# A change to a kernel

A Trainium2 kernel in raw Bass. Each change is traced through the code before it is run; then its result is given, and at the end why.

## The inputs

From the reference program:

~~~python
D_MODEL = 1024
BATCH = 1
SEQ = 1024
DEPTH = 1
M_WIDTH = D_MODEL
M_HEADS = 4
M_HEAD_DIM = M_WIDTH // M_HEADS
M_CHUNK = 128
CONV_WIDTH = 4
A_GROUPS = ((128, 1), (512, 4), (2048, 16))
N_GROUPS = 3
A_HEADS_PER_GROUP = 4
A_HEAD_DIM = 128
A_OUT_WIDTH = A_HEADS_PER_GROUP * A_HEAD_DIM
A_QKV_WIDTH = N_GROUPS * A_OUT_WIDTH
A_BLOCK = 128
ROPE_DIM = A_HEAD_DIM // 4
ROPE_THETA = 500000.0
NORM_EPS = 1e-6
NEG_INF = -1e30
IN_SPLITS = (M_WIDTH, M_WIDTH, M_WIDTH, M_WIDTH, M_WIDTH, 2 * M_HEADS, A_QKV_WIDTH, A_QKV_WIDTH, A_QKV_WIDTH, A_OUT_WIDTH, D_MODEL, D_MODEL)
IN_WIDTH = 5 * M_WIDTH + 2 * M_HEADS + 3 * A_QKV_WIDTH + A_OUT_WIDTH + 2 * D_MODEL
kernel_name = 'hybrid_mlstm_dilated_attn_block'
_drawn_inputs = setup_inputs
def setup_inputs(seed: int = 0) -> dict:
    key = jax.random.key(seed)
    ks = jax.random.split(key, 12)
    f32 = jnp.float32
    nrm = jax.random.normal
    x = nrm(ks[0], (BATCH, SEQ, D_MODEL), f32)
    pre_norm_w = 1.0 + 0.05 * nrm(ks[1], (DEPTH, D_MODEL), f32)
    w_in = nrm(ks[2], (DEPTH, D_MODEL, IN_WIDTH), f32) * D_MODEL ** -0.5
    b_if = jnp.concatenate([0.1 * nrm(ks[3], (DEPTH, M_HEADS), f32), jnp.linspace(3.0, 6.0, M_HEADS, dtype=f32)[None, :] + 0.1 * nrm(ks[4], (DEPTH, M_HEADS), f32)], axis=-1)
    conv_w = nrm(ks[5], (DEPTH, CONV_WIDTH, 2 * M_WIDTH), f32) * CONV_WIDTH ** -0.5
    conv_b = 0.01 * nrm(ks[6], (DEPTH, 2 * M_WIDTH), f32)
    m_norm_w = 1.0 + 0.05 * nrm(ks[7], (DEPTH, M_WIDTH), f32)
    w_proj_m = nrm(ks[8], (DEPTH, M_WIDTH, D_MODEL), f32) * M_WIDTH ** -0.5
    w_proj_a = nrm(ks[9], (DEPTH, A_OUT_WIDTH, D_MODEL), f32) * A_OUT_WIDTH ** -0.5
    w_out = nrm(ks[10], (DEPTH, D_MODEL, D_MODEL), f32) * D_MODEL ** -0.5
    post_norm_w = 1.0 + 0.05 * nrm(ks[11], (DEPTH, D_MODEL), f32)
    return {'x': x, 'pre_norm_w': pre_norm_w, 'w_in': w_in, 'b_if': b_if, 'conv_w': conv_w, 'conv_b': conv_b, 'm_norm_w': m_norm_w, 'w_proj_m': w_proj_m, 'w_proj_a': w_proj_a, 'w_out': w_out, 'post_norm_w': post_norm_w}
def setup_inputs(seed=0):
    import zlib
    import numpy as np
    out = dict(_drawn_inputs(seed))
    spreads = {}
    factors = {'conv_b': 8.0}
    for name, (base, spread) in spreads.items():
        noise = np.random.default_rng([zlib.crc32(name.encode()), seed]).standard_normal(out[name].shape)
        drawn = base * np.exp(spread * noise) if base else spread * noise
        out[name] = jnp.asarray(drawn.astype(out[name].dtype))
    for name, factor in factors.items():
        out[name] = (out[name] * factor).astype(out[name].dtype)
    return out
~~~

## The kernel

This version passes the check below. Parts that the changes do not touch are left out, as marked.

~~~python
from contextlib import ExitStack
import numpy as np
import concourse.bass as bass
from concourse import mybir
from concourse.alu_op_type import AluOpType as ALU
ACT = mybir.ActivationFunctionType
AX = mybir.AxisListType
F32 = mybir.dt.float32
F32R = mybir.dt.float32r
BF16 = mybir.dt.bfloat16
P = 128
DM = 1024
S = 1024
KT = DM // P
NT = S // P
MH, MD = 4, 256
AH, AD, NG = 4, 128, 3
# ... lines 18 to 36 left out
    def __init__(self, kind, form, head=0, part=0, tile=0, width=128):
        self.kind, self.form = kind, form
# ... lines 39 to 43 left out
    out = [Quantum("mconv", "T", h, part=p, tile=d) for p in range(2) for d in range(2)]
# ... lines 45 to 47 left out
def plan():
# ... lines 49 to 55 left out
    for name, count in (("att", AH), ("mlstm", MH)):
        for h in range(count):
# ... lines 58 to 62 left out
            at = 0
# ... lines 64 to 82 left out
def hybrid_kernel(nc, x, w_in, w_pm, w_pa, w_out, b_gate, conv_wt, conv_bt, pre_wt, m_wt, post_w,
                  c_ident, c_mask, c_tril, c_rope, out):
    quanta, slots = plan()
    NQ = len(quanta)
    index = {(q.kind, q.head, q.part, q.tile): i for i, q in enumerate(quanta)}
# ... lines 88 to 122 left out
    evac_no, post_no = {}, {}
    for i, q in enumerate(quanta):
        evac_no[i] = sum(z.kind in BY_ACT for z in quanta[:i + 1])
        post_no[i] = sum((z.kind in BY_DVE) + (z.kind == "y") for z in quanta[:i + 1])
    rope_no = {i: sum(z.kind in ("ka", "qa") for z in quanta[:i + 1]) for i in range(NQ)}
    conv_no = {i: sum(z.kind == "mconv" for z in quanta[:i + 1]) for i in range(NQ)}
    bank_no, keep_no = {}, {}
# ... lines 130 to 138 left out
    for kind, h, n, qs in slots:
# ... lines 140 to 143 left out
        if kind == "att":
            number(bank_no, ("score", h, n, 0))
            number(bank_no, ("score", h, n, 1))
        if kind == "fill" and n == 3:
            for a in range(4):
                for j2 in range(2):
                    number(bank_no, ("cols", a, j2))
            number(bank_no, ("decay",))
        for q in last_qs:
            if quanta[q].kind == "va":
                number(bank_no, ("vT", q, 0))
                number(bank_no, ("vT", q, 1))
        last_qs = qs
        if (kind == "mlstm" and h and n == 1) or (kind == "tail" and n == 1):
            hp = h - 1 if kind == "mlstm" else MH - 1
            for d in range(2):
                for j2 in range(2):
                    number(bank_no, ("hmT", hp, d, j2))
        if kind == "mlstm":
            number(bank_no, ("qk", h, n))
            if n < NT - 1:
                number(keep_no, ("k", h, n))
            if n:
                number(keep_no, ("A", h, n))
            number(bank_no, ("B", h, n))
            if n < NT - 1:
                number(bank_no, ("C", h, n, 0))
                number(bank_no, ("C", h, n, 1))
    ctx = ExitStack()
    with ctx:
        at0 = (nc.sbuf_base + 63) // 64 * 64
# ... lines 175 to 181 stand in the diff
            return nc.alloc_sbuf_tensor_at(name, shape, dt, offset=offset)
        hhi = at("hhi", [P, KT, S], F32R, A_H)
        hlo = at("hlo", [P, KT, S], F32R, A_H + KT * S * 4)
        raw = at("raw", [P, 2, KT, P], F32, A_W)
        whi = at("whi", [P, WSLOTS, KT, P], F32R, A_W + 2 * 4096)
        wlo = at("wlo", [P, WSLOTS, KT, P], F32R, A_W + (2 + WSLOTS) * 4096)
        ka_sb, va_sb, qa_sb, za_sb, mqk, mv_sb, mo_sb, mz_sb = [], [], [], [], [], [], [], []
        for i in range(2):
            b = A_D + i * SET
            ka_sb.append(at(f"ka{i}", [P, NG, S], F32, b))
            va_sb.append(at(f"va{i}", [P, NG, S], F32, b + NG * 4096))
            qa_sb.append(at(f"qa{i}", [P, NG, S], F32, b + 2 * NG * 4096))
            za_sb.append(at(f"za{i}", [P, S], F32, b + 3 * NG * 4096))
            mqk.append(at(f"mqk{i}", [P, 2, 2, S], F32, b))
            mo_sb.append(at(f"mo{i}", [P, NT, MD], F32, b + 16384))
            mv_sb.append(at(f"mv{i}", [P, NT, VE], F32, b + 24576))
            mz_sb.append(at(f"mz{i}", [P, 2, S], F32, b + SET - 8192))
        x_sb = at("x_sb", [P, NT, DM], F32, A_D)
        rows = [at(f"row{i}", [P, S], F32, A_D + SET + i * 4096) for i in range(10)]
        gm_sb = at("gm_sb", [P, KT, S], F32, A_D)
        ga_sb = at("ga_sb", [P, KT, S], F32, A_D + KT * 4096)
        mghi = at("mghi", [P, KT, S], F32R, A_D)
        mglo = at("mglo", [P, KT, S], F32R, A_D + KT * 4096)
        athi = at("athi", [P, AH, S], F32R, A_D + 2 * KT * 4096)
        atlo = at("atlo", [P, AH, S], F32R, A_D + 2 * KT * 4096 + AH * 4096)
        hmhi = at("hmhi", [P, KT, S], F32R, A_H)
        hmlo = at("hmlo", [P, KT, S], F32R, A_H + KT * S * 4)
        y_sb = at("y_sb", [P, NT, DM], F32, A_H)
        x2_sb = at("x2_sb", [P, NT, DM], F32, A_H + NT * DM * 4)
        pw_sb = at("pw_sb", [P, DM], F32, A_D + 2 * KT * 4096)
        pos = [A_E]
        def small(name, shape, dt, size=4):
            t = at(name, shape, dt, pos[0])
            pos[0] += (int(np.prod(shape[1:])) * size + 31) // 32 * 32
            return t
# ... lines 217 to 224 stand in the diff
        mlc = at("mlc", [NT, NG, P, 2], F32, A_E + 4096)
        lead = at("lead", [NT, 2, P], F32, A_E + 4096 + 3072)
        eg = at("eg", [NT, 3, NG, P], F32, A_E + 4096 + 4096)
        tmp = small("tmp", [P, S], F32)
        ident = small("ident", [P, P], F32)
        tril = small("tril", [P, P], F32)
        cols = small("cols", [P, 4, NT, MH], F32)
        decay = small("decay", [P, MH, NT], F32)
        cw = small("cw", [P, 16, 4], F32)
        cb = small("cb", [P, 16], F32)
# ... lines 235 to 265 stand in the diff
        bank = [ctx.enter_context(nc.psum_tensor(f"bank{i}", [P, 512], F32)) for i in range(3)]
        keep = ctx.enter_context(nc.psum_tensor("keep", [P, 512], F32))
        ht_bank = [proj[:, i // 2, i % 2 * 512:(i % 2 + 1) * 512] for i in range(4)] + [b[:] for b in bank] + [keep[:]]
        att_dram = nc.dram_tensor("att_spill", [AOUT, S], F32).ap()
        hm_dram = nc.dram_tensor("hm_spill", [DM, S], F32).ap()
        g_dram = nc.dram_tensor("g_spill", [MH, S], F32).ap()
        ml_dram = nc.dram_tensor("ml_spill", [AH, NG, S, 2], F32).ap()
        share_dram = nc.dram_tensor("share_spill", [AH, NG, S], F32).ap()
        def sem(name):
            return ctx.enter_context(nc.semaphore(name))
# ... lines 276 to 283 left out
        g_in = sem("g_in")
# ... lines 285 to 293 left out
        pe_bank = sem("pe_bank")
        pe_keep = sem("pe_keep")
        pe_pv = sem("pe_pv")
        hi_done = sem("hi_done")
        ht_hi = sem("ht_hi")
        evac = sem("evac")
        a_step = sem("a_step")
        x_sq = sem("x_sq")
        log_done = sem("log_done")
        dec_exp = sem("dec_exp")
        cols_exp = sem("cols_exp")
        p_exp = sem("p_exp")
        out_done = sem("out_done")
# ... lines 307 to 312 stand in the diff
        mg_hi = sem("mg_hi")
        v_step = sem("v_step")
        if_ready = sem("if_ready")
        x_ms = sem("x_ms")
        x_norm = sem("x_norm")
        bank_free = sem("bank_free")
        f_ready = sem("f_ready")
        rows_ready = sem("rows_ready")
        post = sem("post")
        rope_done = sem("rope_done")
        silu_done = sem("silu_done")
        max_done = sem("max_done")
# ... lines 325 to 330 stand in the diff
        chunk_ready = sem("chunk_ready")
        m_ms = sem("m_ms")
        m_norm = sem("m_norm")
        sum_done = sem("sum_done")
        mg_lo = sem("mg_lo")
        y_ms = sem("y_ms")
# ... lines 337 to 342 stand in the diff
        y_rs = sem("y_rs")
        block = ctx.enter_context(nc.Block())
        def tcol(t):
            return proj[:, t % 2, :]
        @block.sync
        def _(sp):
            for t in range(NT):
                if t == 1:
                    sp.dma_start(ident[:], c_ident).then_inc(start_in, 16)
                    sp.dma_start(prew[:], pre_wt).then_inc(start_in, 16)
                    sp.dma_start(ifw[:], w_in[:, C_IF:C_IF + 2 * MH].rearrange("(k p) c -> p k c", p=P)
                                 ).then_inc(start_in, 16)
                sp.dma_start(x_sb[:, t, :], x[t * P:(t + 1) * P, :]).then_inc(x_in[t], 16)
            for dst, src in ((bg, b_gate), (cw, conv_wt), (cb, conv_bt), (mw, m_wt), (tril, c_tril),
                             (mask_sb, c_mask), (rope_sb, c_rope)):
                into = dst[:].bitcast(mybir.dt.uint16) if dst is mask_sb else dst[:]
                sp.dma_start(into, src).then_inc(const_in, 16)
            def columns(q):
# ... lines 361 to 366 left out
                if z.kind == "mconv":
                    return w_in, (C_QM, C_KM)[p] + h * MD + t * P
                if z.kind in ("mv", "mo"):
                    return w_in, (C_VM if z.kind == "mv" else C_OM) + h * MD + p * P
                if z.kind == "mz":
                    return w_in, C_ZM + h * MD + t * P
# ... lines 373 to 401 left out
            for r, (what, i) in enumerate(loads):
                if r == 0:
                    continue
                if what == "w":
# ... lines 406 to 412 left out
                    for h in range(MH):
                        mark = index[("mo", h + 2, 0, 0)] if h < MH - 2 else (
                            index[("gate", 0, 0, 4)] if h == MH - 2 else FIRST_PA - 2)
                        if i == mark:
                            sp.wait_ge(bank_free, bank_no[("hmT", h, 1, 1)] + 1)
# ... lines 418 to 422 left out
                for h in range(MH):
                    if what == "w" and i == (index[("mconv", h + 1, 0, 0)] if h < MH - 1 else index[("gate", 0, 0, 0)]):
# ... lines 425 to 427 left out
                        if h == 1:
                            sp.wait_ge(att_done, AH)
# ... lines 430 to 445 left out
                if what == "w":
                    src, c = columns(i)
                    k = src.shape[0] // P
                    sp.dma_start(raw[:, slot, 0:k, :], src[:, c:c + P].rearrange("(k p) c -> p k c", p=P)
                                 ).then_inc(raw_in[slot], 16)
                else:
                    if what == "att":
                        sp.wait_ge(att_out, 16 * AH)
                        src = att_dram
                    else:
                        sp.wait_ge(hm_out, 16 * MH)
                        src = hm_dram
                    sp.dma_start(raw[:, slot, :, :].rearrange("p k c -> p (k c)"), src[i * P:(i + 1) * P, :]
                                 ).then_inc(raw_in[slot], 16)
            for t in range(NT):
# ... lines 461 to 466 stand in the diff
            else:
                slot = r % 2
                eng.wait_ge(raw_in[slot], 16 * (r // 2 + (1 if slot else 0)))
        def split_views(r):
            what, i = loads[r]
            src = raw[:, r % 2, :, :]
            if what == "w":
                k = AH if quanta[i].kind == "pa" else KT
                return src[:, 0:k, :], whi[:, wslot(i), 0:k, :], wlo[:, wslot(i), 0:k, :]
            flat = src.rearrange("p k c -> p (k c)")
            return (flat, athi[:, i, :], atlo[:, i, :]) if what == "att" else (flat, hmhi[:, i, :], hmlo[:, i, :])
        def split_target_wait(eng, r):
# ... lines 479 to 482 left out
            elif what == "att":
                eng.wait_ge(hm_out, 16 * MH)
# ... lines 485 to 487 left out
        def _(g):
            nc.gpsimd.memset(raw[:, 0, :, :], 0.0).then_inc(g_ready, 1)
            nc.gpsimd.memset(halfneg[:], -0.5).then_inc(g_ready, 1)
            def lo(r):
                src, hi, low = split_views(r)
                raw_wait(g, r)
                if by_pool(r):
                    g.wait_ge(hi_done, r + 1)
                    nc.gpsimd.tensor_tensor(low, src, hi.bitcast(F32), ALU.subtract).then_inc(lo_done, 1)
            g.wait_ge(g_ready, 2)
            for t in range(NT):
                g.wait_ge(x_ms, t + 1)
                nc.gpsimd.tensor_tensor(ssq[:, NT + t:NT + t + 1], ssq[:, t:t + 1], halfneg[:, 0:1], ALU.pow
                                        ).then_inc(x_rs, 1)
            for q in range(3):
                for r in splits_for[q]:
                    lo(r)
            for kind, h, n, qs in slots:
                if (kind == "mlstm" and h and n == 0) or (kind == "tail" and n == 0):
# ... lines 507 to 512 stand in the diff
            for i in range(NT // 2):
                g.wait_ge(y_ms, i + 1)
                nc.gpsimd.tensor_tensor(yrs[:, 2 * i:2 * i + 2], ysum[:, 2 * i:2 * i + 2], halfneg[:, 0:2], ALU.pow
                                        ).then_inc(y_rs, 1)
        @block.tensor
        def _(pe):
            fills = [0]
            def work(key):
                i = bank_no[key]
                assert i == fills[0]
                fills[0] += 1
                if i >= 3:
                    pe.wait_ge(bank_free, i - 2)
                return bank[i % 3]
            def quantum(q):
# ... lines 528 to 530 left out
                if q >= 2:
                    if quanta[q - 2].kind == "y":
                        pe.wait_ge(sq_done, MH * NT + 4 * (q - 1 - FIRST_Y))
                    if quanta[q - 2].kind in BY_DVE:
                        pe.wait_ge(post, post_no[q - 2])
                    else:
                        pe.wait_ge(evac, evac_no[q - 2])
                ws = wslot(q)
                slot = tcol(q)
                if z.form == "T":
                    mhi, mlo, k = hhi, hlo, KT
                    if z.kind == "pa":
                        mhi, mlo, k = athi, atlo, AH
                    if z.kind == "pm":
                        mhi, mlo = hmhi, hmlo
                    for kt in range(k):
                        for w, m in ((whi, mhi), (whi, mlo), (wlo, mhi)):
                            for half in range(2):
                                mm = pe.matmul(slot[:, half * 512:(half + 1) * 512], w[:, ws, kt, :],
# ... lines 550 to 552 left out
                else:
# ... lines 554 to 558 left out
                    for i in range(count):
                        t = first + i
                        for kt in range(KT):
# ... lines 562 to 565 left out
                            for s, w in ((shi, whi), (shi, wlo), (slo, whi)):
                                rhs = w[:, ws:ws + 2, kt, :] if z.width == 256 else w[:, ws, kt, :]
                                mm = pe.matmul(slot[:, i * z.width:(i + 1) * z.width],
# ... lines 569 to 571 left out
                        if z.kind == "y" and i == 1:
                            mm.then_inc(pe_ybank, 1)
                mm.then_inc(pe_quantum, 1)
            def gate_part(kt):
                for m in (hhi, hlo):
                    for half in range(2):
                        mm = pe.matmul(tcol(0)[:, half * 512:(half + 1) * 512], whi[:, wslot(0), kt, :],
                                       m[:, kt, half * 512:(half + 1) * 512],
                                       start=(kt == 0 and m is hhi), stop=(kt == KT - 1 and m is hlo))
                if kt == KT - 1:
                    mm.then_inc(pe_quantum, 1)
            def scores(h, n):
                pe.wait_ge(rope_done, rope_no[index[("qa", h, 0, NG - 1)]])
                for g in range(NG):
# ... lines 586 to 588 left out
                    mm = pe.matmul(b[:, place * P:(place + m) * P], qa_sb[h % 2][:, g, n * P:(n + 1) * P],
                                   ka_sb[h % 2][:, g, (n + 1 - m) * P:(n + 1) * P], start=True, stop=True)
                    if g:
                        mm.then_inc(pe_bank, 1)
            def probabilities(h, n):
# ... lines 594 to 596 left out
                for i in range(count):
                    mm = pe.transpose(b[:, i * P:(i + 1) * P], prob[:, n % 2, i * P:(i + 1) * P], ident[:])
                mm.then_inc(pe_bank, 1)
                b = work(("probT", h, n, 1))
                pe.transpose(b[:, 0:P], prob[:, n % 2, 4 * P:5 * P], ident[:]).then_inc(pe_bank, 1)
            def weigh(h, n):
                pe.wait_ge(bank_free, bank_no[("probT", h, n, 1)] + 1)
                if NT * h + n:
                    pe.wait_ge(out_done, NT * h + n)
                for g in range(NG):
                    m, place = key_tiles(g, n), places(n)[g]
                    for i in range(m):
                        k = n + 1 - m + i
                        mm = pe.matmul(keep[:, g * P:(g + 1) * P], va_sb[h % 2][:, g, k * P:(k + 1) * P],
                                       probT[:, n % 2, (place + i) * P:(place + i + 1) * P],
                                       start=(i == 0), stop=(i == m - 1))
                mm.then_inc(pe_pv, 1)
            def turn_values(q):
                z = quanta[q]
                pe.wait_ge(evac, evac_no[q])
                for j2 in range(2):
                    b = work(("vT", q, j2))
                    for i in range(4):
                        t = 4 * j2 + i
                        mm = pe.transpose(b[:, i * P:(i + 1) * P],
                                          ka_sb[z.head % 2][:, z.tile, t * P:(t + 1) * P], ident[:])
                    mm.then_inc(pe_bank, 1)
# ... lines 624 to 630 stand in the diff
            def chunk_start(h, j):
                qk = mqk[h % 2]
                pe.wait_ge(silu_done, conv_no[index[("mconv", h, 1, 1)]])
                if h == 0 and j == 0:
                    pe.wait_ge(out_done, AH * NT)
                tok = slice(j * P, (j + 1) * P)
                b = work(("qk", h, j))
                for d in range(2):
                    mm = pe.matmul(b[:, 0:P], qk[:, 1, d, tok], qk[:, 0, d, tok], start=(d == 0), stop=(d == 1))
                mm.then_inc(pe_bank, 1)
                if j < NT - 1:
                    keep_wait(keep_no[("k", h, j)])
# ... lines 643 to 672 stand in the diff
                    for j2 in range(2):
                        b = work(("hmT", h, d, j2))
                        for i in range(4):
                            mm = pe.transpose(b[:, i * P:(i + 1) * P],
                                              mo_sb[h % 2][:, 4 * j2 + i, d * P:(d + 1) * P], ident[:])
                        mm.then_inc(pe_bank, 1)
            pe.wait_ge(start_in, 16 * NSTART)
            for t in range(4):
                pe.wait_ge(x_norm, t + 1)
                for kt in range(KT):
                    mm = pe.transpose(ht_bank[kt][:, t * P:(t + 1) * P], x_sb[:, t, kt * P:(kt + 1) * P], ident[:])
                    if t == 3:
                        mm.then_inc(pe_bank, 1)
# ... lines 686 to 689 left out
            for freed, is_gate, kt in sorted(parts):
                pe.wait_ge(bank_free, freed + 1)
# ... lines 692 to 694 left out
                for i in range(4):
                    mm = pe.transpose(ht_bank[kt][:, i * P:(i + 1) * P],
                                      x_sb[:, 4 + i, kt * P:(kt + 1) * P], ident[:])
                mm.then_inc(pe_bank, 1)
            fills[0] = 2 * KT
            last_qs = []
            for kind, h, n, qs in slots:
# ... lines 702 to 709 left out
                if kind == "fill" and n == 3:
                    pe.wait_ge(rows_ready, 1)
                    for a, r in enumerate((rows[6], rows[0], rows[3], rows[2])):
                        for j2 in range(2):
                            b = work(("cols", a, j2))
                            for i in range(4):
                                j = 4 * j2 + i
                                mm = pe.transpose(b[:, i * P:(i + 1) * P], r[:, j * P:(j + 1) * P], ident[:])
                            mm.then_inc(pe_bank, 1)
                    pe.wait_ge(dec_exp, 1)
                    b = work(("decay",))
                    for hh in range(MH):
                        mm = pe.matmul(b[:, hh * NT:(hh + 1) * NT], spread(hh), srow[:, 5, :],
                                       start=True, stop=True)
                    mm.then_inc(pe_bank, 1)
# ... lines 725 to 735 left out
        def _(act):
            steps = [0]
            def step(ins):
                ins.then_inc(a_step, 1)
                steps[0] += 1
                act.wait_ge(a_step, steps[0])
            def hi(r):
                src, h, _ = split_views(r)
                raw_wait(act, r)
                split_target_wait(act, r)
                nc.scalar.activation(h, src, ACT.Copy).then_inc(hi_done, 1)
            def take(q):
# ... lines 748 to 769 left out
                elif z.kind == "mconv":
                    t = z.part * KT + z.head * 2 + z.tile
                    act.wait_ge(cw_ready, 1)
                    ins = nc.scalar.activation(mqk[s][:, z.part, z.tile, :], slot, ACT.Identity,
                                               bias=cb[:, t:t + 1], scale=cw[:, t, 3:4])
# ... lines 775 to 788 left out
                elif z.kind == "gate":
                    dst = (gm_sb, ga_sb)[z.part]
                    if z.part == 1 and z.tile == 0:
                        act.wait_ge(hm_out, 16 * (MH - 1))
                    ins = nc.scalar.activation(dst[:, z.tile, :], slot, ACT.Tanh, scale=0.5)
                ins.then_inc(evac, 1)
            def squares(q):
                act.wait_ge(sq_done, MH * NT + 4 * (q - FIRST_Y))
                for i in range(4):
# ... lines 798 to 802 left out
                    nc.scalar.activation(junk[:, 256 * i:256 * i + 256], tcol(q)[:, 256 * i:256 * i + 256],
                                         ACT.Square, accum_out=ysq[:, t, c:c + 1]).then_inc(sq_done, 1)
            def output(h, n):
                act.wait_ge(pe_pv, NT * h + n + 1)
# ... lines 807 to 809 left out
            def late(q):
                z = quanta[q]
                if z.kind == "mconv":
                    n = conv_no[q]
                    act.wait_ge(post, post_no[q])
                    if n > 1:
                        act.wait_ge(silu_done, n - 1)
                    nc.scalar.activation(tmp[:], mqk[z.head % 2][:, z.part, z.tile, :], ACT.Tanh,
                                         scale=(1.0, 16.0)[z.part]).then_inc(tanh_done, 1)
                if z.kind == "pm":
                    for i, half in enumerate((slice(0, 512), slice(512, 1024))):
                        act.wait_ge(sum_done, 2 * z.tile + i + 1)
                        nc.scalar.activation(mghi[:, z.tile, half], ga_sb[:, z.tile, half], ACT.Copy,
                                             scale=0.5).then_inc(mg_hi, 1)
            for t in range(NT):
# ... lines 825 to 829 left out
                if t == 4:
                    hi(0)
            act.wait_ge(start_in, 16 * NSTART)
            for i, (kt, n2) in enumerate(ht_order):
                act.wait_ge(pe_bank, n2 * KT + kt + 1)
                nc.scalar.activation(hhi[:, kt, n2 * 512:(n2 + 1) * 512], ht_bank[kt], ACT.Copy,
                                     scale=prew[:, kt:kt + 1]).then_inc(ht_hi, 1)
                if i in (10, 15):
                    for r in splits_for[i // 7]:
                        hi(r)
            waiting = []
            for kind, h, n, qs in slots:
# ... lines 842 to 844 left out
                if kind == "att":
                    act.wait_ge(max_done, NT * h + n + 1)
                    for g in range(NG):
                        p = prob[:, n % 2, places(n)[g] * P:(places(n)[g] + key_tiles(g, n)) * P]
                        nc.scalar.activation(p, p, ACT.Exp, bias=ml[:, h % 2, g, n, 0:1], scale=ASCALE,
                                             accum_out=ml[:, h % 2, g, n, 1:2]).then_inc(p_exp, 1)
                if n == 1 and ((kind == "att" and h) or (kind == "mlstm" and h == 0)):
                    act.wait_ge(lead_done, h if kind == "att" else AH)
                    nc.scalar.activation(eg[:, 0], eg[:, 0], ACT.Exp).then_inc(eg_done, 1)
                if kind == "mlstm":
                    c = NT * h + n
                    if n < NT - 1:
                        act.wait_ge(pe_keep, keep_no[("k", h, n)] + 1)
                        if n:
                            act.wait_ge(pe_bank, bank_no[("C", h, n - 1, 1)] + 1)
                        elif h:
# ... lines 861 to 870 stand in the diff
                        if c > 1:
# ... lines 872 to 877 stand in the diff
                        hi(r)
                    act.wait_ge(f_ready, 1)
                    step(nc.scalar.activation(rows[3][:], rows[2][:], ACT.Abs))
                    step(nc.scalar.activation(rows[3][:], rows[3][:], ACT.Exp, scale=-1.0))
                    nc.scalar.activation(rows[3][:], rows[3][:], ACT.Ln, bias=1.0).then_inc(log_done, 1)
                    continue
                if kind == "fill" and n == 2:
                    act.wait_ge(f_ready, 2)
                    nc.scalar.activation(srow[:, 5, :], srow[:, 4, :], ACT.Exp).then_inc(dec_exp, 1)
                if kind == "fill" and n == 6:
                    act.wait_ge(bank_free, bank_no[("cols", 3, 1)] + 1)
                    nc.scalar.activation(cols[:, 1:4, :, :], cols[:, 1:4, :, :], ACT.Exp).then_inc(cols_exp, 1)
# ... lines 890 to 892 left out
                for q in qs:
                    take(q)
                    if kind == "mlstm" and n and q == qs[-1]:
                        act.wait_ge(pe_keep, keep_no[("A", h, n)] + 1)
                        act.wait_ge(chunk_ready, NT * h + n)
                        nc.scalar.activation(inter[:], keep[:, 0:VE], ACT.Copy, scale=cols[:, 1, n, h:h + 1]
                                             ).then_inc(inter_done, 1)
                    if q in now:
                        late(q)
                    for r in split_after(q):
                        hi(r)
                if kind == "mlstm" and n == NT - 1:
                    act.wait_ge(chunk_ready, NT * (h + 1))
                    act.wait_ge(sq_done, NT * h + n)
                    nc.scalar.activation(sq_junk[:], mo_sb[h % 2][:, n, :], ACT.Square,
                                         scale=rden[:, n:n + 1], accum_out=msq[:, n:n + 1]).then_inc(sq_done, 1)
        @block.vector
        def _(dve):
            steps = [0]
            def step(ins):
                ins.then_inc(v_step, 1)
                steps[0] += 1
                dve.wait_ge(v_step, steps[0])
            V = nc.vector
            TS, TT, STT = V.tensor_scalar, V.tensor_tensor, V.scalar_tensor_tensor
            def rope(q):
# ... lines 919 to 926 left out
                TT(t, t, tmp[0:32, :], ALU.add).then_inc(rope_done, 1)
                dve.wait_ge(rope_done, rope_no[q])
            def after(q):
# ... lines 930 to 935 left out
                if z.kind in BY_ACT:
                    dve.wait_ge(evac, evac_no[q])
# ... lines 938 to 941 left out
                elif z.kind == "za":
                    STT(za_sb[s][:], za_sb[s][:], 1.0, slot, ALU.add, ALU.mult).then_inc(post, 1)
# ... lines 944 to 946 left out
                elif z.kind == "mv" and z.part == 1:
                    V.memset(mv_sb[s][:, :, MD:VE], 1.0).then_inc(ones_done, 1)
                elif z.kind == "mconv":
# ... lines 950 to 956 left out
                    dve.wait_ge(tanh_done, conv_no[q])
                    STT(y, tmp[:], 1.0, y, ALU.add, ALU.mult).then_inc(silu_done, 1)
                elif z.kind == "pa":
                    g = ga_sb[:, z.tile, :]
                    STT(g, g, 1.0, slot, ALU.add, ALU.mult).then_inc(post, 1)
                elif z.kind == "pm":
                    g, a = gm_sb[:, z.tile, :], ga_sb[:, z.tile, :]
                    STT(g, g, 1.0, slot, ALU.add, ALU.mult).then_inc(post, 1)
                    dve.wait_ge(post, post_no[q])
                    for half in (slice(0, 512), slice(512, 1024)):
                        TT(a[:, half], a[:, half], g[:, half], ALU.add).then_inc(sum_done, 1)
                    for i, half in enumerate((slice(0, 512), slice(512, 1024))):
                        dve.wait_ge(mg_hi, 2 * z.tile + i + 1)
                        STT(mglo[:, z.tile, half], a[:, half], 0.5, mghi[:, z.tile, half].bitcast(F32),
                            ALU.mult, ALU.subtract).then_inc(mg_lo, 1)
            def lo(r):
                src, h, low = split_views(r)
                dve.wait_ge(hi_done, r + 1)
                TT(low, src, h.bitcast(F32), ALU.subtract).then_inc(vlo_done, 1)
            def result(q):
# ... lines 977 to 987 left out
                for i in range(2):
                    t = 4 * z.part + 2 * i
                    dve.wait_ge(sq_done, MH * NT + 4 * (q - FIRST_Y) + 2 * i + 2)
                    if z.tile == 3:
                        step(V.tensor_reduce(ysum[:, t:t + 2], ysq[:, t:t + 2, :], AX.X, ALU.add))
                        TS(ysum[:, t:t + 2], ysum[:, t:t + 2], 1.0 / DM, EPS, ALU.mult, ALU.add).then_inc(y_ms, 1)
                    TT(y_sb[:, t:t + 2, c], tcol(q)[:, 512 * i:512 * i + 512].rearrange("p (t c) -> p t c", c=256),
                       pw_sb[:, c].unsqueeze(1).broadcast_to([P, 2, 256]), ALU.mult).then_inc(post, 1)
# ... lines 996 to 999 left out
            def gate_rows():
                dve.wait_ge(evac, 1)
# ... lines 1002 to 1025 left out
                TT(dk, bm, mprev, ALU.add).then_inc(f_ready, 1)
# ... lines 1027 to 1032 left out
                TT(rows[2][:], rows[8][:], rows[5][:], ALU.subtract).then_inc(rows_ready, 1)
            def gate_columns():
                for a in range(4):
                    for j2 in range(2):
                        i = bank_no[("cols", a, j2)]
                        dve.wait_ge(pe_bank, i + 1)
                        V.tensor_copy(cols[:, a, 4 * j2:4 * j2 + 4, :],
                                      bank[i % 3][:].rearrange("p (j h x) -> p j h x", j=4, x=32)[:, :, :, 0]
                                      ).then_inc(bank_free, 1)
                i = bank_no[("decay",)]
                dve.wait_ge(pe_bank, i + 1)
                V.tensor_copy(decay[:].rearrange("p h j -> p (h j)"), bank[i % 3][:, 0:MH * NT]
                              ).then_inc(bank_free, 1)
            def head_norm(h):
                dve.wait_ge(sq_done, NT * (h + 1))
                TS(msq[:], msq[:], 1.0 / MD, 4.0 * EPS, ALU.mult, ALU.add).then_inc(m_ms, 1)
# ... lines 1049 to 1055 left out
            def head_gate(h):
                dve.wait_ge(post, post_no[index[("mz", h, 0, 1)]])
                for d in range(2):
                    for j2 in range(2):
                        i = bank_no[("hmT", h, d, j2)]
                        dve.wait_ge(pe_bank, i + 1)
                        z = mz_sb[h % 2][:, d, j2 * 512:(j2 + 1) * 512]
                        STT(z, bank[i % 3][:], mw[:, 2 * h + d:2 * h + d + 1], z, ALU.mult, ALU.mult
                            ).then_inc(bank_free, 1)
            def probabilities_out(h, n):
                if NT * h + n >= 2:
                    dve.wait_ge(pe_pv, NT * h + n - 1)
                for b, (first, w) in enumerate(((0, places(n)[1] + key_tiles(1, n)), (4, 1))):
                    no = bank_no[("probT", h, n, b)]
                    dve.wait_ge(pe_bank, no + 1)
                    V.tensor_copy(probT[:, n % 2, first * P:(first + w) * P], bank[no % 3][:, 0:w * P]
                                  ).then_inc(bank_free, 1)
# ... lines 1073 to 1087 left out
            def combine_groups(h):
                dve.wait_ge(share_in, 16 * (h + 1))
                dve.wait_ge(out_done, NT * (h + 1))
                dve.wait_ge(post, post_no[index[("za", h, 0, 0)]])
# ... lines 1092 to 1098 left out
                STT(z, share_sb[:, 0, :], 0.5, z, ALU.mult, ALU.mult).then_inc(att_done, 1)
# ... lines 1100 to 1102 left out
            V.tensor_copy(raw[:, 0, :, 1:P:32], ifw[:, :, MH:2 * MH]).then_inc(if_ready, 1)
            def hidden_lo(i):
# ... lines 1105 to 1107 left out
                STT(hlo[:, kt, part], ht_bank[kt], prew[:, kt:kt + 1], hhi[:, kt, part].bitcast(F32),
                    ALU.mult, ALU.subtract).then_inc(bank_free, 1)
# ... lines 1110 to 1115 left out
            def mean_square(t):
                dve.wait_ge(x_sq, t + 1)
                TS(ssq[:, t:t + 1], ssq[:, t:t + 1], 1.0 / DM, EPS, ALU.mult, ALU.add).then_inc(x_ms, 1)
            mean_square(0)
            for t in range(NT):
# ... lines 1121 to 1125 left out
                TS(x_sb[:, t, :], x_sb[:, t, :], ssq[:, NT + t:NT + t + 1], None, ALU.mult).then_inc(x_norm, 1)
# ... lines 1127 to 1133 left out
            TS(mw[:], mw[:], 0.5, None, ALU.mult).then_inc(cw_ready, 1)
            last_qs = []
            waiting = []
            for kind, h, n, qs in slots:
# ... lines 1138 to 1145 left out
                if kind == "att":
                    if h >= 2 and n == 0:
                        dve.wait_ge(ml_out, 16 * (h - 1))
                    for g in range(NG):
                        no = bank_no[("score", h, n, g // 2)]
                        dve.wait_ge(pe_bank, no + 1)
                        m, place = key_tiles(g, n), places(n)[g]
                        mask = mask_sb[:, 2 * P:3 * P] if g == 2 else mask_sb[:, (2 - m) * P:2 * P]
                        ins = V.tensor_tensor_reduce(
                            out=prob[:, n % 2, place * P:(place + m) * P],
                            in0=bank[no % 3][:, place % 4 * P:(place % 4 + m) * P], in1=mask,
                            scale=1.0, scalar=-3.0e38, op0=ALU.add, op1=ALU.max, accum_out=pmax[:, g:g + 1])
                        if g:
                            ins.then_inc(bank_free, 1)
                    dve.wait_ge(bank_free, no + 1)
                    TS(ml[:, h % 2, :, n, 0], pmax[:, 0:NG], -ASCALE, None, ALU.mult).then_inc(max_done, 1)
                hp = h - 1 if kind == "att" else AH - 1
                if kind == "fill" and n == 3:
                    gate_columns()
                if hp >= 0 and (kind == "att" or (kind == "mlstm" and h == 0)):
                    if n == 1:
                        compare_groups(hp)
                    if n == 2:
                        group_shares(hp)
                    if n == 4:
                        combine_groups(hp)
                if kind == "mlstm":
                    c = NT * h + n
                    no = bank_no[("qk", h, n)]
                    if n == 0:
# ... lines 1176 to 1185 stand in the diff
                    head_norm(h - 1 if kind == "mlstm" else MH - 1)
                now, waiting = (qs, []) if kind in ("fill", "tail") else (qs[:-1], qs[-1:])
                for q in now:
                    after(q)
                    if kind == "tail":
                        for r in split_after(q):
                            if loads[r][0] != "w":
                                lo(r)
                for q in last_qs:
                    z = quanta[q]
                    if z.kind == "va":
                        for j2 in range(2):
                            no = bank_no[("vT", q, j2)]
                            dve.wait_ge(pe_bank, no + 1)
                            V.tensor_copy(va_sb[z.head % 2][:, z.tile, j2 * 512:(j2 + 1) * 512], bank[no % 3][:]
                                          ).then_inc(bank_free, 1)
                last_qs = qs
                if kind == "mlstm":
                    no = bank_no[("B", h, n)]
                    dve.wait_ge(pe_bank, no + 1)
                    if n:
                        dve.wait_ge(inter_done, (NT - 1) * h + n)
                        TT(total[:], inter[:], bank[no % 3][:, 0:VE], ALU.add).then_inc(bank_free, 1)
# ... lines 1209 to 1215 stand in the diff
                    if n == 0:
                        dve.wait_ge(evac, evac_no[index[("mo", h, 1, 0)]])
                    o = mo_sb[h % 2][:, n, :]
                    STT(o, o, 1.0, total[:, 0:MD], ALU.add, ALU.mult).then_inc(chunk_ready, 1)
                    dve.wait_ge(chunk_ready, NT * h + n + 1)
                    if n < NT - 1:
                        for d in range(2):
                            no = bank_no[("C", h, n, d)]
                            dve.wait_ge(pe_bank, no + 1)
                            if n:
                                STT(state[:, d, :], state[:, d, :], decay[:, h, n:n + 1], bank[no % 3][:, 0:VE],
                                    ALU.mult, ALU.add).then_inc(bank_free, 1)
                            else:
                                V.tensor_copy(state[:, d, :], bank[no % 3][:, 0:VE]).then_inc(bank_free, 1)
# ... lines 1230 to 1242 left out
    return np.eye(P, dtype=np.float32), (mask.view(np.uint32) >> 16).astype(np.uint16), tril, rope
# ... lines 1244 to 1271 left out
~~~

## The check

Each version is built for the chip and then run in the instruction-level simulator with its race detector on. The run must end, and the outputs must be finite and agree with the reference within bounds. A version can fail by a data race, a semaphore race, a deadlock, NaN or inf, wrong values, a read of memory that it has not written, or a refusal by the build. The simulator fills memory that was never written with NaN and refuses most reads of bytes that still belong to an earlier tile.

## Change 1, to the kernel above

~~~diff
--- before.py
+++ after.py
@@ -175,7 +175,7 @@
         A_H = at0
         A_W = A_H + 2 * KT * S * 4
         A_D = A_W + (2 + 2 * WSLOTS) * 4096
-        VE = MD + 1
+        VE = MD + 2
         SET = (4 * 8192 + NT * VE * 4 + 63) // 64 * 64
         A_E = A_D + 2 * SET
         def at(name, shape, dt, offset):
@@ -217,8 +217,8 @@
         rope_sb = small("rope_sb", [64, S], F32)
         share_sb = small("share_sb", [P, NG, S], F32)
         assert A_D + 2 * KT * 4096 + 2 * AH * 4096 <= pos[0]
+        A_M = pos[0]
         mask_sb = small("mask_sb", [P, 3 * P], BF16, 2)
-        A_M = pos[0]
         prob = small("prob", [P, 2, 5 * P], F32)
         probT = small("probT", [P, 2, 5 * P], F32)
         ml = small("ml", [P, 2, NG, NT, 2], F32)
@@ -235,31 +235,34 @@
         prew = small("prew", [P, KT], F32)
         mw = small("mw", [P, KT], F32)
         bg = small("bg", [P, 2], F32)
-        ifw = small("ifw", [P, KT, 2 * MH], F32)
-        srow = small("srow", [P, 8, NT], F32)
+        ifw = at("ifw", [P, KT, 2 * MH], F32, A_M + 768)
+        srow = at("srow", [P, 8, NT], F32, A_M + 1024)
         halfneg = small("halfneg", [P, NT], F32)
         ssq = small("ssq", [P, 2 * NT], F32)
         pmax = small("pmax", [P, 8], F32)
         den = small("den", [P, 2], F32)
-        rden = small("rden", [P, NT], F32)
-        msq = small("msq", [P, NT], F32)
-        mrs = small("mrs", [P, NT], F32)
-        ysq = small("ysq", [P, NT, 4], F32)
         ysum = small("ysum", [P, NT], F32)
         yrs = small("yrs", [P, NT], F32)
         junk = tmp
         mfac = small("mfac", [P, NT], F32)
         neg_g = [at(f"neg_g{i}", [P, S], F32, A_E + i * 4096) for i in range(2)]
+        st_hi, st_lo = (small(f"st_{i}", [P, 2, VE], F32R) for i in ("hi", "lo"))
+        v_hi = small("v_hi", [P, VE], F32R)
         end, pos[0] = pos[0], A_M
         state = small("state", [P, 2, VE], F32)
-        kw = small("kw", [P, MD], F32)
+        kw_hi, kw_lo = (small(f"kw_{i}", [P, MD], F32R) for i in ("hi", "lo"))
+        v_lo = small("v_lo", [P, VE], F32R)
+        q_hi, q_lo = (small(f"q_{i}", [P, 2, P], F32R) for i in ("hi", "lo"))
+        w_hi, w_lo = (small(f"w_{i}", [P, P], F32R) for i in ("hi", "lo"))
         dmat = small("dmat", [P, P], F32)
-        emat = small("emat", [P, P], F32)
-        wmat = small("wmat", [P, P], F32)
         inter = small("inter", [P, VE], F32)
-        total = small("total", [P, VE], F32)
-        sq_junk = small("sq_junk", [P, MD], F32)
-        assert pos[0] <= A_M + 2 * 2 * 5 * P * 4
+        total = inter
+        ysq = small("ysq", [P, NT, 4], F32)
+        rden = small("rden", [P, NT], F32)
+        msq = small("msq", [P, NT], F32)
+        mrs = small("mrs", [P, NT], F32)
+        sq_junk = small("sq_junk", [P, MD], BF16, 2)
+        assert pos[0] <= A_M + 2 * 3 * P + 2 * 2 * 5 * P * 4
         pos[0] = end
         assert pos[0] <= nc.sbuf_usable_end, (pos[0], nc.sbuf_usable_end)
         proj = ctx.enter_context(nc.psum_tensor("proj", [P, 2, 1024], F32))
@@ -307,6 +310,7 @@
         eg_done = sem("eg_done")
         tanh_done = sem("tanh_done")
         kw_done = sem("kw_done")
+        part_hi = sem("part_hi")
         inter_done = sem("inter_done")
         e_done = sem("e_done")
         sq_done = sem("sq_done")
@@ -325,6 +329,8 @@
         lead_done = sem("lead_done")
         share_done = sem("share_done")
         att_done = sem("att_done")
+        kw_lo_done = sem("kw_lo_done")
+        w_done = sem("w_done")
         d_done = sem("d_done")
         cw_ready = sem("cw_ready")
         ones_done = sem("ones_done")
@@ -337,6 +343,7 @@
         y_done = sem("y_done")
         vlo_done = sem("vlo_done")
         lo_done = sem("lo_done")
+        part_lo = sem("part_lo")
         g_ready = sem("g_ready")
         x_rs = sem("x_rs")
         m_rs = sem("m_rs")
@@ -461,6 +468,15 @@
                 sp.wait_ge(y_done, t + 1)
                 sp.dma_start(out[t * P:(t + 1) * P, :], y_sb[:, t, :]).then_inc(y_out, 16)
             sp.wait_ge(y_out, 16 * NT)
+        def chunk_parts(h, n):
+            tok = slice(n * P, (n + 1) * P)
+            out = [("values", mv_sb[h % 2][:, n, :], v_hi[:], v_lo[:])]
+            if n:
+                out += [("queries", mqk[h % 2][:, 0, :, tok], q_hi[:], q_lo[:]), ("state", state[:], st_hi[:], st_lo[:])]
+            return out
+        def part_no(h, n, name):
+            before = h * (1 + 3 * (NT - 1)) + (1 + 3 * (n - 1) if n else 0)
+            return before + ("values", "queries", "state").index(name) + 1
         def raw_wait(eng, r):
             if r == 0:
                 eng.wait_ge(if_ready, 1)
@@ -507,6 +523,10 @@
                     hp = h - 1 if kind == "mlstm" else MH - 1
                     g.wait_ge(m_ms, hp + 1)
                     nc.gpsimd.tensor_tensor(mrs[:], msq[:], halfneg[:], ALU.pow).then_inc(m_rs, 1)
+                if kind == "mlstm":
+                    for name, src, hi_part, lo_part in chunk_parts(h, n):
+                        g.wait_ge(part_hi, part_no(h, n, name))
+                        nc.gpsimd.tensor_tensor(lo_part, src, hi_part.bitcast(F32), ALU.subtract).then_inc(part_lo, 1)
                 for q in qs:
                     for r in split_after(q):
                         lo(r)
@@ -624,7 +644,7 @@
             def spread(h):
                 return ident[:, 32 * h:32 * h + 1].broadcast_to([P, P])
             def keep_wait(i):
-                for kind, done in (("k", kw_done), ("A", inter_done)):
+                for kind, done in (("k", kw_lo_done), ("A", inter_done)):
                     before = sum(k[0] == kind for k, v in keep_no.items() if v < i)
                     if before:
                         pe.wait_ge(done, before)
@@ -643,30 +663,30 @@
                     for d in range(2):
                         mm = pe.transpose(keep[:, d * P:(d + 1) * P], qk[:, 1, d, tok], ident[:])
                     mm.then_inc(pe_keep, 1)
+            def three(out, a, b, start=True, stop=True):
+                for s, m in ((a[0], b[0]), (a[0], b[1]), (a[1], b[0])):
+                    mm = pe.matmul(out, s, m, start=(start and s is a[0] and m is b[0]), stop=(stop and s is a[1]))
+                return mm
             def state_part(h, j):
-                qk = mqk[h % 2]
-                tok = slice(j * P, (j + 1) * P)
                 if j:
                     keep_wait(keep_no[("A", h, j)])
-                    pe.wait_ge(bank_free, bank_no[("C", h, j - 1, 1)] + 1)
+                    pe.wait_ge(part_lo, part_no(h, j, "state"))
                     for d in range(2):
-                        mm = pe.matmul(keep[:, 0:VE], qk[:, 0, d, tok], state[:, d, :],
-                                       start=(d == 0), stop=(d == 1))
+                        mm = three(keep[:, 0:VE], (q_hi[:, d, :], q_lo[:, d, :]), (st_hi[:, d, :], st_lo[:, d, :]),
+                                   start=(d == 0), stop=(d == 1))
                     mm.then_inc(pe_keep, 1)
             def chunk_end(h, j):
-                v = mv_sb[h % 2]
-                pe.wait_ge(bank_free, bank_no[("qk", h, j)] + 1)
-                if j == 0:
-                    pe.wait_ge(evac, evac_no[index[("mv", h, 1, 0)]])
-                    pe.wait_ge(ones_done, h + 1)
+                v = (v_hi[:], v_lo[:])
+                pe.wait_ge(w_done, NT * h + j + 1)
+                pe.wait_ge(part_lo, part_no(h, j, "values"))
                 b = work(("B", h, j))
-                pe.matmul(b[:, 0:VE], wmat[:], v[:, j, :], start=True, stop=True).then_inc(pe_bank, 1)
+                three(b[:, 0:VE], (w_hi[:], w_lo[:]), v).then_inc(pe_bank, 1)
                 if j < NT - 1:
-                    pe.wait_ge(kw_done, (NT - 1) * h + j + 1)
+                    pe.wait_ge(kw_lo_done, (NT - 1) * h + j + 1)
                     for d in range(2):
                         b = work(("C", h, j, d))
-                        pe.matmul(b[:, 0:VE], kw[:, d * P:(d + 1) * P], v[:, j, :],
-                                  start=True, stop=True).then_inc(pe_bank, 1)
+                        cols_d = slice(d * P, (d + 1) * P)
+                        three(b[:, 0:VE], (kw_hi[:, cols_d], kw_lo[:, cols_d]), v).then_inc(pe_bank, 1)
             def head_output(h):
                 pe.wait_ge(m_norm, h + 1)
                 for d in range(2):
@@ -861,10 +881,10 @@
                             act.wait_ge(pe_bank, bank_no[("C", h - 1, NT - 2, 1)] + 1)
                         else:
                             act.wait_ge(cols_exp, 1)
-                        nc.scalar.activation(kw[:], keep[:, 0:MD], ACT.Copy, scale=cols[:, 2, n, h:h + 1]
+                        nc.scalar.activation(kw_hi[:], keep[:, 0:MD], ACT.Copy, scale=cols[:, 2, n, h:h + 1]
                                              ).then_inc(kw_done, 1)
                     act.wait_ge(d_done, c + 1)
-                    nc.scalar.activation(emat[:], dmat[:], ACT.Exp, bias=cols[:, 0, n, h:h + 1]
+                    nc.scalar.activation(dmat[:], dmat[:], ACT.Exp, bias=cols[:, 0, n, h:h + 1]
                                          ).then_inc(e_done, 1)
                     if n:
                         act.wait_ge(chunk_ready, c)
@@ -872,6 +892,20 @@
                             act.wait_ge(sq_done, c - 1)
                         nc.scalar.activation(sq_junk[:], mo_sb[h % 2][:, n - 1, :], ACT.Square,
                                              scale=rden[:, n - 1:n], accum_out=msq[:, n - 1:n]).then_inc(sq_done, 1)
+                if kind == "mlstm":
+                    if n:
+                        act.wait_ge(pe_bank, bank_no[("C", h, n - 1, 1)] + 1)
+                    elif h:
+                        act.wait_ge(pe_bank, bank_no[("B", h - 1, NT - 1)] + 1)
+                    for name, src, h_part, _ in chunk_parts(h, n):
+                        if name == "values" and n == 0:
+                            act.wait_ge(evac, evac_no[index[("mv", h, 1, 0)]])
+                            act.wait_ge(ones_done, h + 1)
+                        if name == "queries":
+                            act.wait_ge(silu_done, conv_no[index[("mconv", h, 1, 1)]])
+                        if name == "state":
+                            act.wait_ge(bank_free, bank_no[("C", h, n - 1, 1)] + 1)
+                        nc.scalar.activation(h_part, src, ACT.Copy).then_inc(part_hi, 1)
                 if kind == "start":
                     take(0)
                     for r in splits_for[3]:
@@ -1176,10 +1210,19 @@
                         dve.wait_ge(g_in, 16 * (h + 1))
                     if c:
                         dve.wait_ge(e_done, c)
+                    else:
+                        dve.wait_ge(pe_pv, AH * NT)
                     TT(dmat[:], neg_g[h % 2][:, n * P:(n + 1) * P], tril[:], ALU.add).then_inc(d_done, 1)
                     dve.wait_ge(pe_bank, no + 1)
                     dve.wait_ge(e_done, c + 1)
-                    TT(wmat[:], bank[no % 3][:, 0:P], emat[:], ALU.mult).then_inc(bank_free, 1)
+                    TT(dmat[:], bank[no % 3][:, 0:P], dmat[:], ALU.mult).then_inc(bank_free, 1)
+                    dve.wait_ge(bank_free, no + 1)
+                    step(V.tensor_copy(w_hi[:], dmat[:]))
+                    TT(w_lo[:], dmat[:], w_hi[:].bitcast(F32), ALU.subtract).then_inc(w_done, 1)
+                    if n < NT - 1:
+                        dve.wait_ge(kw_done, (NT - 1) * h + n + 1)
+                        STT(kw_lo[:], keep[:, 0:MD], cols[:, 2, n, h:h + 1], kw_hi[:].bitcast(F32),
+                            ALU.mult, ALU.subtract).then_inc(kw_lo_done, 1)
                 for q in waiting:
                     after(q)
                 if (kind == "mlstm" and h and n == 0) or (kind == "tail" and n == 0):
@@ -1209,7 +1252,7 @@
                     else:
                         V.tensor_copy(total[:], bank[no % 3][:, 0:VE]).then_inc(bank_free, 1)
                     dve.wait_ge(bank_free, no + 1)
-                    dl = total[:, MD:VE]
+                    dl = total[:, MD:MD + 1]
                     step(STT(den[:, 0:1], dl, -1.0, dl, ALU.mult, ALU.max))
                     step(TT(den[:, 1:2], den[:, 0:1], cols[:, 3, n, h:h + 1], ALU.max))
                     step(V.reciprocal(rden[:, n:n + 1], den[:, 1:2]))
~~~

### Trace

1. Inventory, in diff order.
- VE goes from 257 to 258. A_M moves in front of mask_sb. ifw and srow move to A_M+768 and A_M+1024.
- st_hi, st_lo and v_hi are new permanent tiles. The A_M overlay is redrawn (state, kw pair, v_lo, q pair, w pair, dmat, inter = total, ysq, rden, msq, mrs, BF16 sq_junk).
- New semaphores are part_hi, part_lo, kw_lo_done and w_done. New helpers are chunk_parts and part_no.
- Pool makes the low parts. PE uses `three`, and keep_wait uses kw_lo_done.
- ACT writes kw_hi, in-place Exp on dmat, and the high parts.
- DVE gains a pe_pv wait, the w split and kw_lo, and dl becomes one column.

2. Does the wider VE break the sets? mv takes 8*258*4 = 8256 bytes at b+24576 and ends at b+32832. SET is (32768+8256) = 41024, already a multiple of 64. The old value was 40992 rounded up to 41024, so SET is unchanged. mz starts at b+41024-8192 = b+32832, flush with mv. The memset on `MD:VE` fills both extra columns, and `dl = total[:, MD:MD + 1]` reads one.

3. Overlay offsets from A_M: state 0-2080, kw_hi -3104, kw_lo -4128, v_lo -5184, q_hi -6208, q_lo -7232, w_hi -7744, w_lo -8256, dmat -8768, inter -9824, ysq -9952, rden/msq/mrs -10048, sq_junk -10560. The assert allows 768+10240 = 11008. Under them lie mask 0-768, prob 768-5888 and probT 5888-11008.

4. Total space. Added: 2*2080+1056 = 5216. Removed: ifw 256, srow 256, ysq 128, and three tiles of 32. Net +4480. From A_E: rope 4096, share 12288, mask 768, prob and probT 10240, ml 384, tmp 4096, ident and tril 1024, cols 512, decay 128, cw 256, cb 64, nine 32-byte tiles plus ssq 64 (352), new tiles 5216, sum 39424. With 65536 and 82048 that is 187008, plus (2+2*WSLOTS)*4096. WSLOTS is left out; at 2 the sum is 211584 against about 212992 (208 KiB, the Trainium skill's SBUF page), less the base. At 2 it fits unless the base exceeds 1408; this remains a small risk. The nearby assert holds: 98304 <= 82048+16384.

5. Are ifw and srow dead before prob is written? ifw is copied into raw before if_ready, on DVE. srow row 5 is read by the decay matmul in fill 3, and DVE waits `pe_bank, i + 1` for ("decay",) in gate_columns. DVE then reaches the first att slot and writes prob. rows sit in set 1, which head 1 projections reuse, consistent with fills coming first. The DMAs for mask (0-768) and ifw (768-1024) are disjoint. Later srow uses in left-out lines cannot be checked.

6. First overlay writes at (0,0). dmat spans both probT halves; DVE waits `pe_pv, AH * NT` = 32, after the last weigh. kw_hi waits pe_keep of k(0,0), which PE issues after `out_done, AH * NT`. v_hi follows on ACT, and Pool's v_lo follows part_hi, so v_lo over prob slot 1 is behind the last transposes. state over mask_sb is written by DVE after its own completed mask reads and the C matmul. rden and inter come after B, likewise late enough.

7. part_no by hand: h=0 gives values(0)=1; n=1 gives 2,3,4; n=2 gives 5,6,7; n=7 ends at 22. h=1, n=0: 22+1 = 23. ACT and Pool each iterate the same list once per mlstm slot, so the counts match. Each semaphore has one incrementing engine.

8. Reuse of parts. At n=3 ACT waits pe_bank for C(h,2,1). PE read v in C after waiting part_lo, so both ACT's and Pool's targets are free. At n=0, h=1 the wait is on B(0,7), the last v reader. q and st are read by the A matmuls; the inter_done and B chain puts those before the next slot's parts. PE's exact slot order is left out, but the numbering of keep and bank supports A before B.

9. Source lifetime: Pool reads state after part_hi; could DVE overwrite it? DVE at (h,n) first waits inter_done for B. ACT's inter needs pe_keep A, and PE's A needs `part_lo, part_no(h, j, "state")`. The state update comes afterwards. Queries precede state in part_lo, so mqk is covered by the same wait; mv is covered by the values wait in chunk_end. Projections of head h+2 reach ACT only through later pe_quantum counts.

10. Can ACT's earlier waits deadlock? At n>0 it needs bank_free for C(h,n-1,1), freed at the end of DVE slot n-1. For n>1 that needs inter_done from ACT slot n-1, already issued. In slot n DVE needs e_done and kw_done, both issued by ACT before the parts. At n=0 ACT needs evac of mv(h,1,0) and ones_done. If mv were taken in slot (h,0) itself, ACT would wait on itself; the plan lines are left out, while chunk_start already needs all head convs by then. A deferred mv `after` sits in DVE's `waiting`, which DVE reaches with no need of part_hi. Pool at (h,0) first waits m_ms, produced by head_norm ahead of DVE's B wait. No cycle appears.

11. keep bank. ACT reads keep for kw_hi, then DVE waits `kw_done` before reading it, so the two readers do not collide. PE's A(h,j) calls keep_wait, which counts k(h,j) through kw_lo_done. At j=7 no k exists and the DVE block is guarded by `n < NT - 1`. The k transposes at n+1 wait inter_done.

12. kw_hi is rewritten after C(h,n-1,1), which waited kw_lo_done, so DVE's read is finished. w_hi/w_lo are rewritten in the next slot after DVE waited pe_bank for B. In-place dmat: Exp signals e_done, TT waits it, `bank_free, no + 1` completes TT, `step` completes w_hi, and w_lo signals w_done. The next dmat write is behind B, which waited w_done.

13. total = inter. ACT writes inter at n only after `chunk_ready, NT * h + n`, which the last reader of total at n-1 raises. At n=0 DVE alone writes it.

14. `three` flags: first product starts, a[1] product stops; the tuple objects keep identity. A over d=0,1 starts once and stops once. Outputs are 258 fp32, inside a 512 bank. Each F32R operand has a writer of F32R type; Pool touches no PSUM; STT and TT take one PSUM input. Columns are even. The product kept is hi*hi+hi*lo+lo*hi, close to fp32. BF16 sq_junk is discarded; accum_out is fp32.

15. Weighing: no fault was found. The riskiest new access is Pool's read of state against DVE's rewrite, closed by part_lo before A and inter_done before B. Residual doubts are the left-out slot plan and the byte margin. The forecast is a pass.

Verdict before the run: it passes the check (chance of passing: 82 in 100).

### Result

The version passed the check.

## Why change 1 passed

A near version failed with a data race:

~~~text
RaceCondition: Single-core race (core 0)
WRITE(dmat_133) without proper synchronization with prior op READ(probT_96) which is PE instruction #3191, but this WRITE is only synchronized with PE instructions through #3187.
Prior Instruction I-4908 :  PE Matmult out=[dt.float32@keep_set+256:[[512, 128], [1, 128]]] in=[dt.float32@probT_96_set+512:[[1280, 128], [1, 128]], dt.float32@va1_63_set+2816:[[3072, 128], [1, 128]]] start_tensor_calc=True stop_tensor_calc=True tile_size=(128, 128) tile_position=(0, 0)  update:S[pe_pv]++1
[cut]
~~~

From that version to this one:

~~~diff
--- before.py
+++ after.py
@@ -1211,4 +1211,6 @@
                     if c:
                         dve.wait_ge(e_done, c)
+                    else:
+                        dve.wait_ge(pe_pv, AH * NT)
                     TT(dmat[:], neg_g[h % 2][:, n * P:(n + 1) * P], tril[:], ALU.add).then_inc(d_done, 1)
                     dve.wait_ge(pe_bank, no + 1)
~~~

The place most easily broken is the first `dmat` write of the mLSTM phase. The new overlay puts `dmat` 8256 to 8768 bytes past `A_M`. `probT` slot 0 is 5888 to 8448 and slot 1 is 8448 to 11008, so `dmat` lies over both. PE still reads them in the last `weigh` calls.

DVE's earlier wait, in `probabilities_out(3, 7)`, asks only `pe_pv` >= 30. That covers weighs up to (3, 5). The added `dve.wait_ge(pe_pv, AH * NT)` asks for 32, which covers (3, 6) and (3, 7).

Without it, the near version failed on WRITE(dmat_133) against READ(probT_96). The read matrix is at element 512 of slot 0 (place 4), the output at `keep` element 256 (g = 2), and `va1` at 2816 = 2*1024 + 6*128. With the final `pe_pv` increment, this is likely `weigh(3, 6)`, the 31st. The shared bytes are 8256 to 8448.

In the kernel before change 1 `dmat` lay inside `prob` slot 1. PE's transposes read that, and DVE had already waited `pe_bank` for them.

The rule is from the message: a write needs a synchronization that reaches the earlier read on the other engine. The chip was not run; the Trainium skill's architecture page likewise says engines are ordered only by semaphores.

The trace in hindsight. The forecast was right. Step 6 decided it: it placed `dmat` across both `probT` halves and named the 32-count wait as reaching the last weigh. Step 15 nevertheless ranked Pool's read of `state` as riskiest.

One statement is false. Step 11 says "The k transposes at n+1 wait inter_done". At (0, 1) no ("A", ...) entry precedes in `keep_no`, so `keep_wait` waits only `kw_lo_done` >= 1, which is enough there. The byte sums of steps 3 and 4 recount correctly.

Steps 4, 5, 8, 9 and 10 leaned on left-out lines (`WSLOTS`, slot order, projection takes). The pass settles for the simulator that the build had space and that nothing deadlocked or raced.

To carry over. When an overlay is re-packed, recompute which old tile each new tile covers, and check that its first writer waits for that tile's last reader: moving `dmat` from `prob` to `probT` changed the needed wait from `pe_bank` to `pe_pv` at 32.
